# TensorE accounting of the softmax-exponential semaphore across the pipelined head tiles of the mixer

A Trainium2 kernel in raw Bass, reviewed for correctness before it was run.

## The reference

~~~python
import math
import jax, jax.numpy as jnp
from jax import lax
import numpy as np
D_MODEL = 1024
BATCH = 1
SEQ = 512
DEPTH = 2
HEAD_DIM = 64
N_DIFF = 4
DIFF_V = 2 * HEAD_DIM
N_FOX = 8
N_SB = 8
N_BRANCH = 3
D_FF = 2816
Q_BLOCK = 128
EPS = 1e-6
SUBLN_EPS = 1e-5
A_QK = N_DIFF * 2 * HEAD_DIM
W_A = N_DIFF * DIFF_V
W_B = N_FOX * HEAD_DIM
W_C = N_SB * HEAD_DIM
IN_SIZES = (A_QK, A_QK, W_A, W_B, W_B, W_B, N_FOX, W_C, W_C, W_C, N_BRANCH * D_MODEL)
N_IN = 9 * 512 + N_FOX + N_BRANCH * D_MODEL
kernel_name = "hybrid_diff_fox_stickbreak_macaron"
def _rmsnorm(x, g, eps=EPS):
    x32 = x.astype(jnp.float32)
    y = x32 * lax.rsqrt(jnp.mean(x32 * x32, axis=-1, keepdims=True) + eps)
    return (y * g.astype(jnp.float32)).astype(x.dtype)
def _swiglu(x, w1, w3, w2):
    return (jax.nn.silu(x @ w1) * (x @ w3)) @ w2
def _alibi_slopes(n_heads):
    return jnp.asarray([2.0 ** (-8.0 * (h + 1) / n_heads) for h in range(n_heads)], jnp.float32)
def _sweep(block_fn, seq):
    out = lax.map(block_fn, jnp.arange(seq // Q_BLOCK))
    nb, b, h, qb, e = out.shape
    return out.transpose(1, 0, 3, 2, 4).reshape(b, nb * qb, h * e)
def _diff_attention(q, k, v, lq1, lk1, lq2, lk2, subln_g, lam_init):
    b, s = q.shape[:2]
    q = q.reshape(b, s, N_DIFF, 2, HEAD_DIM)
    k = k.reshape(b, s, N_DIFF, 2, HEAD_DIM)
    v = v.reshape(b, s, N_DIFF, DIFF_V)
    f32 = jnp.float32
    lam = (jnp.exp(jnp.sum(lq1.astype(f32) * lk1.astype(f32)))
           - jnp.exp(jnp.sum(lq2.astype(f32) * lk2.astype(f32))) + lam_init)
    slopes = _alibi_slopes(N_DIFF)[:, None, None, None]
    scale = 1.0 / math.sqrt(HEAD_DIM)
    key_pos = jnp.arange(s)
    def block(i):
        qb = lax.dynamic_slice_in_dim(q, i * Q_BLOCK, Q_BLOCK, axis=1)
        dist = (i * Q_BLOCK + jnp.arange(Q_BLOCK))[:, None] - key_pos[None, :]
        logits = (jnp.einsum('bqhcd,bkhcd->bhcqk', qb, k).astype(f32) * scale
                  - slopes * dist.astype(f32))
        logits = jnp.where(dist >= 0, logits, -jnp.inf)
        p = jax.nn.softmax(logits, axis=-1)
        attn = p[:, :, 0] - lam * p[:, :, 1]
        return jnp.einsum('bhqk,bkhe->bhqe', attn.astype(v.dtype), v)
    o = _sweep(block, s).reshape(b, s, N_DIFF, DIFF_V)
    o = _rmsnorm(o, subln_g, SUBLN_EPS) * (1.0 - lam_init)
    return o.reshape(b, s, W_A)
def _forgetting_attention(q, k, v, f_logit, f_bias):
    b, s = q.shape[:2]
    q = q.reshape(b, s, N_FOX, HEAD_DIM)
    k = k.reshape(b, s, N_FOX, HEAD_DIM)
    v = v.reshape(b, s, N_FOX, HEAD_DIM)
    f32 = jnp.float32
    log_f = jax.nn.log_sigmoid(f_logit.astype(f32) + f_bias.astype(f32))
    c = jnp.cumsum(log_f, axis=1).transpose(0, 2, 1)
    scale = 1.0 / math.sqrt(HEAD_DIM)
    key_pos = jnp.arange(s)
    def block(i):
        qb = lax.dynamic_slice_in_dim(q, i * Q_BLOCK, Q_BLOCK, axis=1)
        cq = lax.dynamic_slice_in_dim(c, i * Q_BLOCK, Q_BLOCK, axis=2)
        dist = (i * Q_BLOCK + jnp.arange(Q_BLOCK))[:, None] - key_pos[None, :]
        logits = (jnp.einsum('bqhd,bkhd->bhqk', qb, k).astype(f32) * scale
                  + cq[..., :, None] - c[..., None, :])
        logits = jnp.where(dist >= 0, logits, -jnp.inf)
        p = jax.nn.softmax(logits, axis=-1)
        return jnp.einsum('bhqk,bkhe->bhqe', p.astype(v.dtype), v)
    return _sweep(block, s)
def _stick_breaking_attention(q, k, v):
    b, s = q.shape[:2]
    q = q.reshape(b, s, N_SB, HEAD_DIM)
    k = k.reshape(b, s, N_SB, HEAD_DIM)
    v = v.reshape(b, s, N_SB, HEAD_DIM)
    f32 = jnp.float32
    scale = 1.0 / math.sqrt(HEAD_DIM)
    key_pos = jnp.arange(s)
    def block(i):
        qb = lax.dynamic_slice_in_dim(q, i * Q_BLOCK, Q_BLOCK, axis=1)
        dist = (i * Q_BLOCK + jnp.arange(Q_BLOCK))[:, None] - key_pos[None, :]
        strict = dist > 0
        z = jnp.einsum('bqhd,bkhd->bhqk', qb, k).astype(f32) * scale
        log_keep = jnp.where(strict, jax.nn.log_sigmoid(-z), 0.0)
        later = lax.cumsum(log_keep, axis=3, reverse=True) - log_keep
        w = jnp.where(strict, jnp.exp(jax.nn.log_sigmoid(z) + later), 0.0)
        return jnp.einsum('bhqk,bkhe->bhqe', w.astype(v.dtype), v)
    return _sweep(block, s)
def setup_inputs(seed: int = 0) -> dict:
    key = jax.random.key(seed)
    ks = jax.random.split(key, 24)
    f32 = jnp.float32
    def nrm(k, shape, fan_in):
        return jax.random.normal(k, shape, f32) * fan_in ** -0.5
    def gain(k, shape):
        return 1.0 + 0.05 * jax.random.normal(k, shape, f32)
    return {
        "x": jax.random.normal(ks[0], (BATCH, SEQ, D_MODEL), f32),
        "ffn1_norm": gain(ks[1], (DEPTH, D_MODEL)),
        "ffn1_w1": nrm(ks[2], (DEPTH, D_MODEL, D_FF), D_MODEL),
        "ffn1_w3": nrm(ks[3], (DEPTH, D_MODEL, D_FF), D_MODEL),
        "ffn1_w2": nrm(ks[4], (DEPTH, D_FF, D_MODEL), D_FF),
        "mix_norm": gain(ks[5], (DEPTH, D_MODEL)),
        "w_in": nrm(ks[6], (DEPTH, D_MODEL, N_IN), D_MODEL),
        "forget_bias": jax.random.uniform(ks[7], (DEPTH, N_FOX), f32, 1.0, 4.0),
        "diff_lq1": 0.1 * jax.random.normal(ks[8], (DEPTH, HEAD_DIM), f32),
        "diff_lk1": 0.1 * jax.random.normal(ks[9], (DEPTH, HEAD_DIM), f32),
        "diff_lq2": 0.1 * jax.random.normal(ks[10], (DEPTH, HEAD_DIM), f32),
        "diff_lk2": 0.1 * jax.random.normal(ks[11], (DEPTH, HEAD_DIM), f32),
        "diff_subln": gain(ks[12], (DEPTH, DIFF_V)),
        "proj_a": nrm(ks[13], (DEPTH, W_A, D_MODEL), W_A),
        "proj_b": nrm(ks[14], (DEPTH, W_B, D_MODEL), W_B),
        "proj_c": nrm(ks[15], (DEPTH, W_C, D_MODEL), W_C),
        "w_out": nrm(ks[16], (DEPTH, D_MODEL, D_MODEL), D_MODEL),
        "ffn2_norm": gain(ks[17], (DEPTH, D_MODEL)),
        "ffn2_w1": nrm(ks[18], (DEPTH, D_MODEL, D_FF), D_MODEL),
        "ffn2_w3": nrm(ks[19], (DEPTH, D_MODEL, D_FF), D_MODEL),
        "ffn2_w2": nrm(ks[20], (DEPTH, D_FF, D_MODEL), D_FF),
        "final_norm": gain(ks[21], (D_MODEL,)),
    }
def reference(x, ffn1_norm, ffn1_w1, ffn1_w3, ffn1_w2, mix_norm, w_in, forget_bias,
              diff_lq1, diff_lk1, diff_lq2, diff_lk2, diff_subln, proj_a, proj_b, proj_c,
              w_out, ffn2_norm, ffn2_w1, ffn2_w3, ffn2_w2, final_norm):
    split_idx = np.cumsum(IN_SIZES)[:-1].tolist()
    h = x
    b, s, _ = x.shape
    for l in range(DEPTH):
        h = h + 0.5 * _swiglu(_rmsnorm(h, ffn1_norm[l]), ffn1_w1[l], ffn1_w3[l], ffn1_w2[l])
        u = _rmsnorm(h, mix_norm[l])
        z = u @ w_in[l]
        (a_q, a_k, a_v, b_q, b_k, b_v, b_f, c_q, c_k, c_v, g) = jnp.split(z, split_idx, axis=-1)
        lam_init = 0.8 - 0.6 * math.exp(-0.3 * l)
        o_a = _diff_attention(a_q, a_k, a_v, diff_lq1[l], diff_lk1[l], diff_lq2[l],
                              diff_lk2[l], diff_subln[l], lam_init)
        o_b = _forgetting_attention(b_q, b_k, b_v, b_f, forget_bias[l])
        o_c = _stick_breaking_attention(c_q, c_k, c_v)
        gates = jax.nn.sigmoid(g.reshape(b, s, N_BRANCH, D_MODEL))
        m = (gates[:, :, 0] * (o_a @ proj_a[l])
             + gates[:, :, 1] * (o_b @ proj_b[l])
             + gates[:, :, 2] * (o_c @ proj_c[l]))
        h = h + m @ w_out[l]
        h = h + 0.5 * _swiglu(_rmsnorm(h, ffn2_norm[l]), ffn2_w1[l], ffn2_w3[l], ffn2_w2[l])
    return _rmsnorm(h, final_norm)
_drawn_inputs = setup_inputs
def setup_inputs(seed=0):
    import zlib
    import numpy as np
    out = dict(_drawn_inputs(seed))
    spreads = {}
    factors = {'diff_lq1': 3.531, 'diff_lk2': 3.203}
    for name, (base, spread) in spreads.items():
        noise = np.random.default_rng([zlib.crc32(name.encode()), seed]).standard_normal(out[name].shape)
        drawn = base * np.exp(spread * noise) if base else spread * noise
        out[name] = __import__('jax').numpy.asarray(drawn.astype(out[name].dtype))
    for name, factor in factors.items():
        out[name] = (out[name] * factor).astype(out[name].dtype)
    return out
~~~

## The kernel before

This version deadlocked:

~~~text
DeadlockException: Deadlock detected!
simulate(): machine quiescent with 42 timeline(s) still parked — deadlock:
  core 0 I-12771: parked on DeviceAcquire { device: Engine { engine: Pool, component: WAIT_STAGE }, role: OTHER, parts: DeviceParts { mask: 65535, mode: 0 } }
  core 0 I-12788: parked on SemWait { wait: SyncWait { sync_type: semaphore, id: 108, ant_name: Some("w_set"), wait_mode: sem_ge_reg, wait_value: None, wait_reg: Some("SP_tmp_82") }, receive_overhead_ns: 0 }
  core 0 I-138: parked on SemWait { wait: SyncWait { sync_type: semaphore, id: 130, ant_name: Some("forget_mm"), wait_mode: sem_ge_imm, wait_value: Some(2), wait_reg: None }, receive_overhead_ns: 35 }
  core 0 I-140: parked on DeviceAcquire { device: Engine { engine: Pool, component: WAIT_STAGE }, role: OTHER, parts: DeviceParts { mask: 65535, mode: 0 } }
  core 0 I-142: parked on DeviceAcquire { device: Engine { engine: Pool, component: WAIT_STAGE }, role: OTHER, parts: DeviceParts { mask: 65535, mode: 0 } }
  core 0 I-144: parked on DeviceAcquire { device: Engine { engine: Pool, component: WAIT_STAGE }, role: OTHER, parts: DeviceParts { mask: 65535, mode: 0 } }
  core 0 I-1538: parked on DeviceAcquire { device: Engine { engine: PE, component: WAIT_STAGE }, role: OTHER, parts: DeviceParts { mask: 65535, mode: 0 } }
[cut]
~~~

Parts that the change does not touch are left out, as marked.

~~~python
from contextlib import ExitStack, contextmanager
import math
import numpy as np
import concourse.bass as bass
from concourse import mybir
F32 = mybir.dt.float32
F32R = mybir.dt.float32r
BF16 = mybir.dt.bfloat16
F16 = mybir.dt.float16
ACT = mybir.ActivationFunctionType
ALU = mybir.AluOpType
AX_X = mybir.AxisListType.X
P = 128
D_MODEL, SEQ, DEPTH, D_FF = 1024, 512, 2, 2816
HEAD = 64
N_DIFF, N_FOX, N_SB = 4, 8, 8
EPS, SUBLN_EPS = 1e-6, 1e-5
ND = D_MODEL // P
NF = D_FF // P
NQ = SEQ // P
NT = 4
SCALE = 1.0 / math.sqrt(HEAD)
LN_EXP = "natural_log_exp_and_others"
NEG = -1.0e30
UNIT = 8
SLOTS = 3
QK_TILES = 18
FFN_A_UNITS = 2 * NF + 1
W2_UNITS = 3
HEAD_UNITS = 9
TAIL_UNITS = 9
OUT_UNITS = ND + 1
LAYER_UNITS = 2 * (FFN_A_UNITS + W2_UNITS * ND) + HEAD_UNITS * NT + TAIL_UNITS * ND // 2 + OUT_UNITS
N_UNITS = DEPTH * LAYER_UNITS
assert LAYER_UNITS % SLOTS == 0 and FFN_A_UNITS % SLOTS == 0 and OUT_UNITS % SLOTS == 0
Q_OFF = [P * i * (i + 1) // 2 for i in range(NQ)]
K_OFF = [P * (j * NQ - j * (j - 1) // 2) for j in range(NQ)]
TRI = P * NQ * (NQ + 1) // 2
PT_OFF = K_OFF[:-1] + [K_OFF[-1] + P]
PT_SIZE = TRI + P
WIDE = 2 * P
V_COLS = 3 * 2 * SEQ
GAINS = 3 * DEPTH + 1
P_GAIN = 0
P_SUBLN = P_GAIN + GAINS * ND
P_FB = P_SUBLN + DEPTH
P_WF = P_FB + DEPTH
P_END = P_WF + DEPTH * ND * N_FOX
C_IDENT, C_ONES, C_SEL = 0, P, 2 * P
C_MASK = C_SEL + N_FOX + N_DIFF
C_EPS = C_MASK + 4
C_END = C_EPS + 2
R_IDENT, R_CAUSAL, R_STRICT, R_NEGTRI, R_NEGONES, ROUNDED = 0, 1, 2, 3, 4, 5
IN_BF16 = R_NEGTRI
TAIL_ORDER = (1, 2, 0)
ALIBI_L, ALIBI_R = 4 * N_FOX, 5 * N_FOX
def lam_init(layer):
    return 0.8 - 0.6 * math.exp(-0.3 * layer)
class Counts:
# ... lines 60 to 66 left out
    def value(self, sem, ahead=0):
        if self.base[sem] is None:
            self.base[sem] = self.eng.snap(self.reg[sem])
        return self.base[sem] + (self.more[sem] + ahead)
    def skip(self, sem, n=1):
        self.more[sem] += n
    def next(self, sem, n=1):
# ... lines 74 to 94 left out
def trunk(nc, x, stream, params, lambdas, const, const_r, const_b, out):
    ctx = ExitStack()
    with ctx:
        def sb(name, cols, dt=F32):
            return ctx.enter_context(nc.sbuf_tensor(name, [P, cols], dt))
        O_HI, O_LO = 0, 3 * NT * SEQ
        QK = 2 * O_LO
        PT_HI = QK + QK_TILES * SEQ
        PT_LO = PT_HI + PT_SIZE
        AREA = PT_LO + PT_SIZE
        assert AREA >= NF * 2 * SEQ
        M_HI, M_LO = QK, QK + ND * SEQ
# ... lines 107 to 158 left out
        ps = ctx.enter_context(nc.psum_tensor("ps", [P, 8, SEQ], F32))
# ... lines 160 to 165 left out
        def sem(name):
            return ctx.enter_context(nc.semaphore(name))
# ... lines 168 to 205 left out
        max_set = sem("max_set")
        exp_set = sem("exp_set")
        prob_set = sem("prob_set")
        probs_turned = sem("probs_turned")
# ... lines 210 to 227 left out
        m_set = sem("m_set")
        y_set = sem("y_set")
        stored = sem("stored")
        block = ctx.enter_context(nc.Block())
        @block.sync
        def _(sp):
            half = ND * SEQ // 2
            sp.dma_start(par[:], params).then_inc(x_landed[0], 16)
            sp.dma_start(cst[:], const).then_inc(x_landed[0], 16)
            sp.dma_start(h[:, 0:half], x[:, 0:half]).then_inc(x_landed[0], 16)
            counts = Counts(sp, [w_set])
            def load(unit, k):
                sp.dma_start(w_raw[:, k * UNIT * P:(k + 1) * UNIT * P], stream[unit, :, :]).then_inc(landed[k], 16)
            load(0, 0)
            sp.dma_start(h[:, half:], x[:, half:]).then_inc(x_landed[1], 16)
            load(1, 1)
            load(2, 2)
            sp.dma_start(scratch[:, 0:ROUNDED * P], const_r).then_inc(small_landed, 16)
            sp.dma_start(scratch[:, 1024:1024 + 2 * SEQ], const_b).then_inc(small_landed, 16)
            sp.dma_start(scratch[:, 5 * SEQ:6 * SEQ], lambdas).then_inc(small_landed, 16)
            with counts.turns(0, N_UNITS // SLOTS) as i:
                for k in range(SLOTS):
                    sp.wait_ge(w_set, counts.next(w_set))
                    sp.dma_start(w_raw[:, k * UNIT * P:(k + 1) * UNIT * P],
                                 stream[bass.ds(i * SLOTS + SLOTS + k, 1), :, :].rearrange("a p n -> p (a n)")
                                 ).then_inc(landed[k], 16)
            for d in range(ND):
                sp.wait_ge(y_set, d + 1)
                sp.dma_start(out[:, d * SEQ:(d + 1) * SEQ], tile(d)).then_inc(stored, 16)
            sp.wait_ge(stored, 16 * ND)
            for k in range(SLOTS):
                sp.wait_ge(landed[k], 16 * (N_UNITS // SLOTS + 1))
        @block.gpsimd
        def _(pool):
            for layer in range(DEPTH):
                pool.wait_ge(forget_mm, layer + 1)
                pool.memset(q_rest(2, 0)[half(1), :].bitcast(F32), 0.0).then_inc(pads_set, 1)
                pool.wait_ge(pads_set, 4 * layer + 1)
                pool.memset(q_rest(2, 1)[half(0), :].bitcast(F32), 0.0).then_inc(pads_set, 1)
                for n, part in enumerate((PT_HI, PT_LO)):
                    pool.wait_ge(pads_set, 4 * layer + 2 + n)
                    zeros = area[:, part + PT_OFF[-1] - P:part + PT_OFF[-1]]
                    pool.memset(zeros.bitcast(F32), 0.0).then_inc(pads_set, 1)
        @block.tensor
        def _(pe):
            c = Counts(pe, [w_set, u_set, acc_set, rstd_set, up_set, g_set, h_set, wf_set, staged,
                            rows_set, qk_set, v_set, exp_set, prob_set, pt_set, o_sq, o_rstd, o_norm,
                            o_whole_set, o_set, tail_read, m_set, pads_set])
            def three(dst, hi, lo, x_hi, x_lo, start, stop, **kw):
                pe.matmul(dst, hi, x_hi, start=start, stop=False, **kw)
                pe.matmul(dst, hi, x_lo, start=False, stop=False, **kw)
                return pe.matmul(dst, lo, x_hi, start=False, stop=stop, **kw)
            def u(k):
                return u_hi[:, k * SEQ:(k + 1) * SEQ], u_lo[:, k * SEQ:(k + 1) * SEQ]
            def u_unit(bank, k, part=(0, UNIT), first=False):
                if part[0] == 0:
                    pe.wait_ge(w_set, c.next(w_set))
                for b in range(*part):
                    if first:
                        pe.wait_ge(u_set, c.next(u_set))
                    last = three(ps[:, bank, :], slot(w_hi, k, b), slot(w_lo, k, b), *u(b),
                                 start=b == 0, stop=b == UNIT - 1)
                return last
            def sum_of_squares():
                pe.wait_ge(acc_set, c.next(acc_set, ND))
                pe.matmul(ps[:, 7, :], ones, acc, start=True, stop=True).then_inc(ms_set, 1)
            def ffn():
                pe.wait_ge(up_set, c.next(up_set))
                u_unit(0, 0, first=True).then_inc(unit_done, 1)
                sum_of_squares()
                u_unit(1, 1).then_inc(unit_done, 2)
                c.skip(w_set)
                with c.turns(0, NF // 3) as _i:
                    for f in range(3):
                        pe.wait_ge(up_set, c.next(up_set))
                        pair = (f + 1) % 3
                        u_unit(2 * pair, 2 * f % SLOTS).then_inc(unit_done, 1)
                        u_unit(2 * pair + 1, (2 * f + 1) % SLOTS).then_inc(unit_done, 1)
                pe.wait_ge(rstd_set, c.next(rstd_set))
                with c.turns(0, ND // 2) as _i:
                    for d in range(2):
                        pe.wait_ge(h_set, c.next(h_set))
                        for k in range(W2_UNITS):
                            pe.wait_ge(w_set, c.next(w_set))
                            for b in range(min(UNIT, NF - k * UNIT)):
                                f = k * UNIT + b
                                if f == 0:
                                    pe.wait_ge(g_set, c.peek(g_set, NF - 3))
                                elif f >= NF - 3:
                                    pe.wait_ge(g_set, c.peek(g_set, f + 1))
                                last = three(ps[:, 6 + d, :], slot(w_hi, k, b), slot(w_lo, k, b),
                                             g_hi(f), g_lo(f), start=f == 0, stop=f == NF - 1)
                            last.then_inc(unit_done, 1)
                c.skip(g_set, NF)
            def forget():
                pe.wait_ge(const_set, 2)
                pe.wait_ge(wf_set, c.next(wf_set))
                for k in range(ND):
                    at = PT_HI + k * P
                    last = three(ps[:, AUX, :], area[:, at:at + P], area[:, at + ND * P:at + ND * P + P], *u(k),
                                 start=k == 0, stop=k == ND - 1)
                last.then_inc(forget_mm, 1)
                pe.wait_ge(rstd_set, c.next(rstd_set))
            def scores(branch, hd):
                pe.wait_ge(rows_set, c.next(rows_set))
                if hd == 0:
                    pe.wait_ge(qk_set, c.next(qk_set, 2))
                elif branch == 0:
                    pe.wait_ge(exp_set, c.next(exp_set, NQ))
                for i in range(NQ):
                    pe.matmul(ps[:, SB0 + i, i * P:(i + 1) * P], ident_b, causal_b, start=True, stop=True)
                for i in range(NQ):
                    n, m = max(WIDE, (i + 1) * P), slice(i * P, (i + 1) * P)
                    dst = ps[:, SB0 + i, 0:n]
                    pe.matmul(dst, q_twice(branch, hd)[:, m], k_both(branch, hd)[:, 0:n], start=False, stop=False,
                              skip_group_check=True)
                    pe.matmul(dst, q_rest(branch, hd)[:, m], k_bias(branch, hd)[:, 0:n], start=False, stop=True,
                              skip_group_check=True).then_inc(score_set, 1)
            def turn_probs(buf):
                for i in range(NQ):
                    pe.wait_ge(prob_set, c.next(prob_set))
                    for j in range(i + 1):
                        at = Q_OFF[i] + j * P
                        last = pe.transpose(ps[:, SB0 + j, (i - j) * P:(i - j + 1) * P], prob[buf][:, at:at + P], ident)
                last.then_inc(probs_turned, 1)
            def turn_values(st):
                for j in range(NQ):
                    last = pe.transpose(ps[:, AUX, j * P:(j + 1) * P], tile(st)[:, j * P:(j + 1) * P], ident)
                last.then_inc(turned, 1)
            def wide_keys(j):
                n = max(WIDE, (NQ - j) * P)
                end = PT_OFF[j] + (NQ - j) * P
                return n, area[:, PT_HI + end - n:PT_HI + end], area[:, PT_LO + end - n:PT_LO + end]
            def weighted_whole():
                pe.wait_ge(v_set, c.next(v_set))
                pe.wait_ge(o_whole_set, c.next(o_whole_set))
                for j in range(NQ):
                    pe.wait_ge(pt_set, c.next(pt_set))
                    n, w_hi_j, w_lo_j = wide_keys(j)
                    last = three(ps[:, OB, SEQ - n:SEQ], val_block(0, 0, j), val_block(0, 1, j), w_hi_j, w_lo_j,
                                 start=j == 0, stop=j == NQ - 1)
                last.then_inc(o_mm, 1)
            def weighted(branch, hd, before=True):
                if hd == 0:
                    pe.wait_ge(v_set, c.next(v_set))
                if (branch, hd) != (2, 0):
                    pe.wait_ge(o_whole_set, c.next(o_whole_set))
                elif before:
                    pe.wait_ge(o_norm, c.next(o_norm))
                for j in range(NQ):
                    pe.wait_ge(pt_set, c.next(pt_set))
                    n, w_hi_j, w_lo_j = wide_keys(j)
                    v = val_block(branch, hd, j)
                    pe.matmul(ps[:, OB, SEQ - n:SEQ], v, w_hi_j, start=j == 0, stop=False)
                    last = pe.matmul(ps[:, OB, SEQ - n:SEQ], v, w_lo_j, start=False, stop=j == NQ - 1)
                last.then_inc(o_mm, 1)
            def stick_scores(hd):
                if hd == 0:
                    pe.wait_ge(qk_set, c.next(qk_set, 2))
                k = k_both(2, hd)
                for j in range(NQ):
                    pe.matmul(stick_bank(j)[:, 0:P], ident_b, strict_b, start=True, stop=True)
                for j in range(NQ):
                    m, n = slice(j * P, (j + 1) * P), max(WIDE, (NQ - j) * P)
                    dst = ps[:, SB0 + j, 0:n]
                    pe.matmul(dst, k[:, m], q_twice(2, hd)[:, SEQ - n:], start=False, stop=False,
                              skip_group_check=True)
                    pe.matmul(dst, k[:, m], q_rest(2, hd)[:, SEQ - n:], start=False, stop=True,
                              skip_group_check=True).then_inc(score_set, 1)
            def stick_sums():
                for i in range(NQ):
                    pe.wait_ge(pt_set, c.next(pt_set))
                    n, *parts = wide_keys(i)
                    for j in range(i + 1):
                        width = max(WIDE, (NQ - j) * P)
                        for part in parts:
                            last = pe.matmul(ps[:, SB0 + j, width - n:width], negtri_r if i == j else negones_r,
                                             part, start=False, stop=i == NQ - 1, skip_group_check=True)
                        if i == NQ - 1:
                            last.then_inc(stick_set, 1)
            def diff_norm(bank=AUX):
                pe.wait_ge(o_sq, c.next(o_sq))
                pe.matmul(ps[:, bank, :], ones, tile(7), start=True, stop=True).then_inc(o_ms, 1)
            def unit(k, first_block=0, end=UNIT, first=False, before=True):
                if first_block == 0 and (k > 1 or k == 0 and before):
                    pe.wait_ge(staged, c.next(staged, 1 if k else 2))
                last = u_unit(k % 2, k % SLOTS, (first_block, end), first)
                if end == UNIT:
                    last.then_inc(unit_done, 1)
            def rest_of_tile(unit):
                unit(0, 0, 3)
                turn_values(0)
                unit(0, 3)
                turn_probs(1)
                unit(1, 0, 2)
                weighted(1, 1)
                scores(0, 0)
                unit(1, 2, 7)
                scores(0, 1)
                unit(1, 7)
            def heads(before):
                if before:
                    rest_of_tile(unit)
                    unit(2)
                    turn_probs(0)
                    unit(3, 0, 3)
                    weighted_whole()
                    unit(3, 3, 5)
                    diff_norm()
                else:
                    unit(0, first=True, before=False)
                    sum_of_squares()
                    forget()
                    unit(1)
                    unit(2)
                    unit(3, 0, 5)
                    pe.wait_ge(pads_set, c.next(pads_set, 4))
                stick_scores(0)
                unit(3, 5)
                unit(4, 0, 6)
                if before:
                    pe.wait_ge(o_rstd, c.next(o_rstd))
                turn_values(0)
                stick_sums()
                unit(4, 6)
                unit(5, 0, 3)
                weighted(2, 0, before)
                stick_scores(1)
                unit(5, 3)
                unit(6, 0, 7)
                stick_sums()
                unit(6, 7)
                unit(7, 0, 4)
                weighted(2, 1)
                scores(1, 0)
                turn_values(1)
                unit(7, 4)
                unit(8, 0, 2)
                turn_probs(0)
                unit(8, 2)
                weighted(1, 0)
                scores(1, 1)
                c.skip(exp_set, 3 * NQ)
            def mixer():
                heads(False)
                for _t in range(1, NT):
                    heads(True)
                def gate(k, first_block=0, end=UNIT):
                    last = u_unit(k, k, (first_block, end))
                    if end == UNIT:
                        last.then_inc(unit_done, 1)
                rest_of_tile(gate)
                pe.wait_ge(v_set, c.peek(v_set))
                gate(2, 0, 5)
                turn_probs(0)
                gate(2, 5, 7)
                weighted_whole()
                gate(2, 7)
                diff_norm(SB0)
                c.skip(o_rstd)
                c.skip(o_norm)
                tail()
                c.skip(o_set, 3 * NT)
            def branch_products(k0, b0, banks, waits):
                for n, branch in enumerate(TAIL_ORDER):
                    if n == 0:
                        pe.wait_ge(o_set, c.peek(o_set, 3 * NT - 1))
                    if branch == 0:
                        pe.wait_ge(o_set, c.peek(o_set, 3 * NT))
                    pe.wait_ge(tail_read, c.peek(tail_read, waits[n]))
                    for k in range(NT):
                        b = b0 + n * NT + k
                        s, b = (k0 + b // UNIT) % SLOTS, b % UNIT
                        if b == 0:
                            pe.wait_ge(w_set, c.next(w_set))
                        at = (branch * NT + k) * SEQ
                        last = three(ps[:, banks[n], :], slot(w_hi, s, b), slot(w_lo, s, b),
                                     area[:, O_HI + at:O_HI + at + SEQ], area[:, O_LO + at:O_LO + at + SEQ],
                                     start=k == 0, stop=k == NT - 1)
                        if b == UNIT - 1 or k == NT - 1:
                            last.then_inc(unit_done if b == UNIT - 1 else proj_mm, 1)
            def tail():
                def products():
                    branch_products(0, 0, (5, 6, 3), (9, 2, 3))
                    branch_products(1, 4, (7, 4, 5), (7, 12, 12 + 1))
                def gates(before):
                    for k in range(3):
                        pe.wait_ge(tail_read, c.peek(tail_read, before + k))
                        u_unit(k, k).then_inc(unit_done, 1)
                with c.turns(0, ND // 2 - 1) as _i:
                    products()
                    gates(10)
                    gates(12 + 4)
                    c.skip(tail_read, 12)
                products()
                gates(10)
                c.skip(tail_read, 12)
                def out_blocks(d, blocks):
                    for b in blocks:
                        if d == 0:
                            pe.wait_ge(m_set, c.next(m_set))
                        last = three(ps[:, 6 + d % 2, :], slot(w_hi, d % SLOTS, b), slot(w_lo, d % SLOTS, b),
                                     area[:, M_HI + b * SEQ:M_HI + (b + 1) * SEQ],
                                     area[:, M_LO + b * SEQ:M_LO + (b + 1) * SEQ], start=b == 0, stop=b == UNIT - 1)
                    return last
                for d in range(2):
                    pe.wait_ge(h_set, c.next(h_set))
                    pe.wait_ge(tail_read, c.peek(tail_read, (2, 7)[d]))
                    pe.wait_ge(w_set, c.next(w_set))
                    out_blocks(d, range(UNIT - 1))
                for d in range(2):
                    out_blocks(d, (UNIT - 1,)).then_inc(unit_done, 1)
                for d in range(2, ND):
                    pe.wait_ge(h_set, c.next(h_set))
                    pe.wait_ge(w_set, c.next(w_set))
                    out_blocks(d, range(UNIT)).then_inc(unit_done, 1 if d < ND - 1 else 2)
                c.skip(w_set)
            with c.turns(0, DEPTH) as _l:
                ffn()
                mixer()
                ffn()
            sum_of_squares()
        SQ = tile(5)
        def times(gain):
            return par[:, bass.ds(gain, 1)]
        wf_bank = area[:, PT_HI:PT_HI + 2 * ND * P]
        def neg_max(buf, i):
            return stat[:, 4 * buf + i:4 * buf + i + 1]
        def total(buf, i):
            return stat[:, 8 + 4 * buf + i:9 + 4 * buf + i]
        def inverse(buf, i):
            return stat[:, 16 + 4 * buf + i:17 + 4 * buf + i]
        def wf_source(layer, k):
            at = P_WF + layer * (ND * N_FOX) + k * N_FOX
            return par[:, bass.ds(at, N_FOX)].unsqueeze(1).broadcast_to([P, P // N_FOX, N_FOX])
        def keys(part, j):
            return area[:, part + PT_OFF[j]:part + PT_OFF[j] + (NQ - j) * P]
        def key_block(buf, j):
            return prob[buf][:, K_OFF[j]:K_OFF[j] + (NQ - j) * P]
        def query_block(buf, i):
            return prob[buf][:, Q_OFF[i]:Q_OFF[i] + (i + 1) * P]
        def half_tile(hd):
            return ps[:, AUX, :].rearrange("p (j e) -> p j e", j=NQ)[:, :, hd * HEAD:(hd + 1) * HEAD]
        def half_val(branch, hd, part):
            at = HEAD * (hd ^ part)
            return val(branch, hd).rearrange("p (j e) -> p j e", j=NQ)[:, :, at:at + HEAD]
        @block.scalar
        def _(act):
            c = Counts(act, [*landed, unit_done, act_done, h_set, ms_set, gate_in, hid_set, forget_in,
                             staged, turned, score_set, max_set, probs_turned, sp_set, stick_set, o_mm, o_ms,
                             o_whole_set, o_norm, tail_read, m_mid])
            def hi(dst, src):
                return act.activation(dst, src, ACT.Copy)
            def split(k, after=True):
                if after:
                    act.wait_ge(unit_done, c.next(unit_done))
                act.wait_ge(landed[k], c.next(landed[k], 16))
                hi(w_hi[:, k * UNIT * P:(k + 1) * UNIT * P], w_raw[:, k * UNIT * P:(k + 1) * UNIT * P]
                   ).then_inc(w_hi_set, 1)
            def u_part(at, gain):
                act.activation(u_hi[:, bass.ds(at, SEQ)], h[:, bass.ds(at, SEQ)], ACT.Copy, scale=times(gain)
                               ).then_inc(u_hi_set, 1)
            def follow(at, gain):
                act.wait_ge(h_set, c.next(h_set))
                u_part(at, gain)
                act.activation(SQ, h[:, bass.ds(at, SEQ)], ACT.Square).then_inc(sq_set, 1)
            def norm():
                act.preload_act_table_set(LN_EXP)
                act.wait_ge(ms_set, c.next(ms_set))
                act.activation(rstd[:], ps[:, 7, :], ACT.Ln, bias=cst[:, C_EPS:C_EPS + 1],
                               scale=1.0 / D_MODEL).then_inc(act_done, 1)
                act.wait_ge(act_done, c.next(act_done))
                act.activation(rstd[:], rstd[:], ACT.Exp, scale=-0.5).then_inc(rstd_set, 1)
            def hidden(at, k0, k1):
                split(k0)
                act.wait_ge(gate_in, c.next(gate_in))
                act.activation(tile(2), tile(0), ACT.Silu).then_inc(gate_out, 1)
                split(k1)
                act.wait_ge(hid_set, c.next(hid_set))
                hi(area[:, bass.ds(at, SEQ)], tile(3)).then_inc(g_hi_set, 1)
            def ffn(gain):
                norm()
                act.preload_act_table(ACT.Silu)
                hidden(0, 0, 1)
                split(2)
                with c.turns(0, NF // 3) as i:
                    for f in range(3):
                        hidden(i * (6 * SEQ) + (f + 1) * (2 * SEQ), 2 * f % SLOTS, (2 * f + 1) % SLOTS)
                with c.turns(0, ND // 2) as i:
                    for d in range(2):
                        for k in range(W2_UNITS):
                            split(k)
                        follow((i * 2 + d) * SEQ, gain + (i * 2 + d))
            def forget(layer):
                for k in range(ND):
                    dst = wf_bank[:, k * P:(k + 1) * P].rearrange("p (r n) -> p r n", n=N_FOX)
                    last = hi(dst, wf_source(layer, k))
                last.then_inc(wf_hi_set, 1)
                norm()
                split(0)
                qk_hi(2, 0, 0)
                act.wait_ge(forget_in, c.next(forget_in))
                act.activation(tile(2), tile(3), ACT.Abs).then_inc(act_done, 1)
                act.wait_ge(act_done, c.next(act_done))
                act.activation(tile(2), tile(2), ACT.Exp, scale=-1.0).then_inc(act_done, 1)
                act.wait_ge(act_done, c.next(act_done))
                act.activation(tile(2), tile(2), ACT.Ln, bias=1.0).then_inc(forget_out, 1)
                act.wait_ge(forget_in, c.next(forget_in))
                hi(run_rounded, tile(4)).then_inc(forget_out, 1)
            def key_bias():
                act.wait_ge(forget_in, c.next(forget_in))
                for branch in (1, 0):
                    for hd in range(2):
                        hi(k_bias(branch, hd)[half(1 - hd), :], tile(6)[half(1 - hd), :])
            def qk_hi(branch, which, k, takes=1):
                act.wait_ge(staged, c.next(staged, takes))
                for hd in range(2):
                    src = tile(k % 2)[half(hd), :]
                    if which == 0:
                        hi(q_twice(branch, hd)[half(1 - hd), :], src)
                        last = hi(q_twice(branch, hd)[half(hd), :], src)
                    else:
                        last = hi(k_both(branch, hd)[half(hd), :], src)
                        if branch != 2:
                            last = hi(k_bias(branch, hd)[half(hd), :], src)
                last.then_inc(qk_hi_set, 1)
            def exps(buf, i):
                c.skip(score_set)
                act.wait_ge(max_set, c.next(max_set))
                act.activation(query_block(buf, i), ps[:, SB0 + i, 0:(i + 1) * P], ACT.Exp,
                               bias=neg_max(buf, i), accum_out=total(buf, i)).then_inc(exp_set, 1)
            def turned_hi(j):
                if j == 0:
                    act.wait_ge(probs_turned, c.next(probs_turned))
                hi(keys(PT_HI, j), ps[:, SB0 + j, 0:(NQ - j) * P]).then_inc(pt_hi_set, 1)
            def stick_logs(step):
                if step < NQ:
                    act.wait_ge(score_set, c.next(score_set))
                    act.activation(key_block(0, step), stick_bank(step), ACT.Abs).then_inc(act_done, 1)
                if 0 <= step - 1 < NQ:
                    act.wait_ge(act_done, c.next(act_done))
                    k = key_block(0, step - 1)
                    act.activation(k, k, ACT.Exp, scale=-1.0).then_inc(act_done, 1)
# ... lines 671 to 811 left out
            def mixer(layer, gain):
# ... lines 813 to 816 left out
                rest_of_tile(NT, project=False)
                c.skip(staged)
                turned_hi(0)
                turned_hi(1)
# ... lines 821 to 832 left out
                def mixed_hi(at):
                    c.skip(tail_read, 3)
                    act.wait_ge(m_mid, c.next(m_mid))
                    hi(area[:, bass.ds(at, SEQ)], tile(4)).then_inc(m_hi_set, 1)
# ... lines 837 to 852 left out
                split(2)
            c.skip(h_set, 2)
            c.skip(tail_read, 9)
            for k in range(2):
                act.wait_ge(x_landed[k], 16 * (3 - 2 * k))
# ... lines 858 to 877 left out
        def _(dve):
            c = Counts(dve, [w_hi_set, unit_done, vec_done, h_set, sq_set, acc_set, u_hi_set, rstd_set, gate_out,
                             gate_in, up_set, g_hi_set, wf_hi_set, forget_mm, forget_in, forget_out, qk_hi_set,
                             v_hi_set, score_set, exp_set, log_set, pt_hi_set, o_rstd, o_norm, o_rest_set, o_hi_set,
                             proj_mm, tail_read, m_mid, m_hi_set, prob_set, qk_set])
            def lo(dst, src, hi_part):
# ... lines 884 to 903 left out
            def hidden(at, pair, k0, k1):
                a, b, e, v = tile(0), tile(1), tile(2), tile(3)
                dve.wait_ge(unit_done, c.next(unit_done))
                dve.tensor_tensor(a, ps[:, 2 * pair, :], rstd[:], ALU.mult).then_inc(gate_in, 1)
                c.skip(gate_in)
                split(k0)
                dve.wait_ge(unit_done, c.next(unit_done))
# ... lines 911 to 935 left out
            def forget(layer):
# ... lines 937 to 968 left out
                dve.scalar_tensor_tensor(neg, soft, mask(3), neg, ALU.mult, ALU.add).then_inc(forget_in, 1)
                c.skip(forget_in)
            def stage(k, scale):
                take(k, scale)
# ... lines 973 to 982 left out
            def qk_lo(branch, which, k):
# ... lines 984 to 990 left out
                last.then_inc(qk_set, 1)
                c.skip(qk_set)
            def rows(head, branch, hd):
                o = half(1 - hd)
# ... lines 995 to 999 left out
            def share_out(buf, i, done):
                dve.wait_ge(exp_set, c.next(exp_set))
                dve.reciprocal(inverse(buf, i), total(buf, i)).then_inc(vec_done, 1)
                dve.wait_ge(vec_done, c.next(vec_done))
                q = query_block(buf, i)
                dve.tensor_scalar(q, q, inverse(buf, i), None, ALU.mult).then_inc(done, 1)
                c.skip(done)
            def difference(i, layer):
                dve.wait_ge(vec_done, c.peek(vec_done, 0))
                dve.wait_ge(exp_set, c.next(exp_set))
                dve.reciprocal(inverse(1, i), total(1, i)).then_inc(vec_done, 1)
                dve.wait_ge(vec_done, c.next(vec_done))
# ... lines 1012 to 1019 left out
            def stick_softplus(j):
                c.skip(score_set)
                dve.wait_ge(log_set, c.next(log_set))
                k = key_block(1, j)
# ... lines 1024 to 1167 left out
            def gates(splits=True):
                for k in range(3):
# ... lines 1170 to 1173 left out
                    dve.tensor_tensor(tile(6 * (k % 2)), ps[:, k, :], rstd[:], ALU.mult).then_inc(tail_read, 1)
                    c.skip(tail_read)
                    if splits:
                        split(k)
# ... lines 1178 to 1231 left out
            dve.sem_inc(tail_read, 9)
            c.skip(up_set, 3)
            c.skip(h_set, 2)
            c.skip(tail_read, 9)
            dve.memset(acc, 0.0).then_inc(vec_done, 1)
            dve.wait_ge(vec_done, c.next(vec_done))
# ... lines 1238 to 1334 left out
def small_params(a):
    p = np.zeros((P, P_END), np.float32)
    gains = []
    for n in range(DEPTH):
        gains += [a["ffn1_norm"][n], a["mix_norm"][n], a["ffn2_norm"][n]]
        p[:, P_SUBLN + n] = a["diff_subln"][n]
        p[:, P_FB + n] = np.tile(a["forget_bias"][n], P // N_FOX)
# ... lines 1342 to 1346 left out
def lambda_rows(a):
    rows = [a[f"diff_l{x}{m}"][n] for x in "qk" for n in range(DEPTH) for m in (1, 2)]
    return np.tile(np.concatenate(rows)[None, :], (P, 1))
def kernel(**inputs):
# ... lines 1351 to 1362 left out
    aps = [nc.dram_tensor(name, v.shape, F32, kind="ExternalInput").ap() for name, v in arrays.items()]
    out = nc.dram_tensor("out", (P, ND * SEQ), F32, kind="ExternalOutput").ap()
# ... lines 1365 to 1368 left out
~~~

## The change

Each head tile runs four softmax heads, and each head raises `exp_set` by `NQ`. The last two heads of a tile, `scores(0, 0)` and `scores(0, 1)`, are issued by `rest_of_tile` during the next tile or during the gate units. The change splits the skipped counts to match that order: `2 * NQ` at the end of `heads` for the two forgetting heads, and `NQ` at the end of `rest_of_tile` for the second differential head. The wait in `scores(0, 1)` then asks for the exponentials of `scores(0, 0)`, which frees the score banks.

~~~diff
--- before.py
+++ after.py
@@ -424,8 +424,9 @@
                 scores(0, 0)
                 unit(1, 2, 7)
                 scores(0, 1)
                 unit(1, 7)
+                c.skip(exp_set, NQ)
             def heads(before):
                 if before:
                     rest_of_tile(unit)
                     unit(2)
@@ -466,9 +467,9 @@
                 turn_probs(0)
                 unit(8, 2)
                 weighted(1, 0)
                 scores(1, 1)
-                c.skip(exp_set, 3 * NQ)
+                c.skip(exp_set, 2 * NQ)
             def mixer():
                 heads(False)
                 for _t in range(1, NT):
                     heads(True)
~~~

## The check

The check is the build for the chip, then a run in the instruction-level simulator with its race detector on. The run must end, and the outputs must be finite and agree with the reference within bounds. The ways it can end:

A. it passes
B. a data race: two accesses to the same memory (SBUF, PSUM or DRAM) that nothing orders, a PSUM bank conflict among them
C. a semaphore race: a wait that different increments can meet, or an increment or clear that is not ordered with a wait and can change what the wait sees
D. deadlock or hang: instructions wait on each other for ever, whether the build finds the cycle, the simulator stops, or the run times out
E. NaN or inf turns up in an output or on the way
F. wrong values: finite, but they differ from the reference by more than the check allows
G. a read of memory that was never written or still holds another tile's data, or an access out of bounds
H. the build refuses the kernel: no space, an operand or instruction that the hardware rules do not allow, or a check of the builder such as low-precision accumulation
I. the chip stops the program with an error

## The review, before the run

**`exp_set`, the changed counter.** `exps` raises it once per query block, in ACT program order. By the first `scores(0, 1)`, heads (1,0), (1,1) and (0,0) have been issued, so 12 increments can arrive.
- Before the change, `heads(False)` skipped 12 and the wait asked for 16. The missing four come only after `scores(0, 1)` itself, which explains the deadlock.
- Now the skip is 8, the wait asks for 12, and the new skip brings the count to 16. `heads` then takes it to 24, and the later waits are 28, 44 and 60.
- The last `rest_of_tile(gate)` ends at 64, which is 16 × `NT`. The DEPTH loop stays aligned.
- The wait is also sufficient for the banks. `exps` waits for `max_set`, so both readers of a score bank are finished.

**Other TensorE counts per layer.**
- `o_rstd` and `o_norm`: three waits plus one skip each, 4. Safe.
- `qk_set`: 6 per tile. `v_set`: 3 per tile. `o_whole_set`: 4 per tile. `pads_set`: 4 per layer. Safe.
- `tail_read`: 12 skipped in each of 4 turns, with a lead of 9 from `dve.sem_inc(tail_read, 9)`. Consistent.
- Weight units in the tail: 3 + 3·9 + 6 = 36, which matches `TAIL_UNITS * ND // 2`.

**Score banks and probability buffers.** `scores(0, 0)` follows `weighted(1, 1)`, whose four `pt_set` waits release the banks filled by `turn_probs(1)`. Bank 2 is guarded before `gate(2, 0, 5)` by `pe.wait_ge(v_set, c.peek(v_set))`. Both look sound.

**`staged`, the place that deserves the least trust.** It tells TensorE that VectorE has taken a unit out of bank `k % 2` into `tile(k % 2)`.
- There are nine projection units per tile. ACT's `takes` argument and its final `c.skip(staged)` point to one increment per unit, or 36 per layer.
- TensorE uses `staged` only in `unit`. `heads(False)` consumes 7, because units 0 and 1 do not wait. Each of the three `heads(True)` consumes 2 + 7 = 9. The total is 34.
- `gate` waits for no `staged`, and `mixer` skips none, although it does skip `o_rstd`, `o_norm` and `o_set`.

First consequence, in layer 0: the last `rest_of_tile(gate)` writes bank 0 in `gate(0, 0, 3)`, and `turn_values(0)` then reads `tile(0)`. Unit 8 used that bank and that tile, and nothing visible orders VectorE's take of unit 8 before either access. The `w_set` wait for gate 0 concerns slot 0, last used by unit 6. `weighted(1, 0)` and `scores(1, 1)` wait for `pt_set` and `rows_set`, which need not follow that take. `unit(0)` carries an explicit wait of 2 for the same hazard.

Second consequence, in layer 1: TensorE's base is 34 while the semaphore holds 36. `unit(2)` asks for 35 and `unit(3)` for 36, so both pass at once. `unit(2)` restarts bank 0 with `start=b == 0` while VectorE's take of unit 0 is unordered. The waits between them (`acc_set`, `const_set`, `wf_set`, `rstd_set`, `w_set`) all stem from work that precedes the take. Later units wait for the take four units back, not two.

"PSUM — Partial Sum Buffer" in the Trainium skill says that TensorE writing while VectorE reads the same bank and quadrant is an error which the hardware does not arbitrate. A race detector should report either place. Only hidden VectorE ordering could close the first; the second is a count mismatch in visible TensorE code.

**Deadlock again.** The earlier run stopped at the first `rest_of_tile`, so later tiles, the gate overlap and the tail have not run in this form. `unit(1, 7)` signals `unit_done` only after `scores(0, 1)`. ACT must therefore finish the (0,0) exponentials, and VectorE the maxima they wait for, before waiting for that unit. Their order is hidden.

**Numerics, shapes and build.** Nothing here changes; only wait values differ.

Chances: A 24%, B 43%, C 4%, D 16%, E 2%, F 8%, G 2%, H 0.5%, I 0.5%.

Forecast: B.

## The result

The version failed with a data race.

~~~text
PsumBankConflict: PSUM bank conflict (core 0): DVE READ(ps) and the earlier PE WRITE(ps) both use PSUM bank 0, partitions 0-31, and nothing orders them: the earlier instruction is PE instruction #3208 and engine DVE is only synchronized with PE instructions through #3181. Two engines may not access one 2048-byte PSUM bank within the same 32-partition quadrant at the same time, reads included and whether or not their bytes overlap (here partitions 0-127 on PE and 0-127 on DVE): the bank is one single-ported RAM per partition and the hardware does not arbitrate. On trn2 the NEFF runs to completion and NRT reports TRAINIUM_NC_ERROR_TYPE_PSUM_COLLISION (NRT_EXEC_COMPLETED_WITH_ERR, code 1004), a colliding read can return corrupted data and a colliding Activation or DVE write is mostly dropped; measured for every pairing of a PE write, an Activation read or write and a DVE read or write in one block, clean across quadrants and across banks. Order the two with a semaphore wait, or put them on different banks. (neuron-cc's scheduler fences such pairs, in a pass concourse does not run; Tile serializes the accesses to each PSUM bank.)
Prior Instruction I-3340 :  PE Matmult out=[dt.float32@ps_set:[[4096, 128], [1, 512]]] in=[dt.float32r@u_hi_set+1024:[[4096, 128], [1, 512]], dt.float32r@w_hi_set+256:[[3072, 128], [1, 128]]] start_tensor_calc=False stop_tensor_calc=False tile_size=(128, 128) tile_position=(0, 0) 
Current Instruction I-11192 : DVE TensorScalarPtr wait:S[unit_done]>=R[DVE_tmp_11189] out=[dt.float32@scratch_set:[[4096, 128], [1, 512]]] in=[dt.float32@ps_set:[[4096, 128], [1, 512]], 1, dt.float32@rstd_set:[[512, 128], [1, 512]]] op0=AluOpType.mult reverse0=False op1=AluOpType.mult reverse1=False apply_transpose=False is_tensor_scalar_addr=False is_scalar_tensor_tensor=True is_tensor_tensor_scan=False negate_second_output=False  update:S[staged]++1
  Fil
~~~

## The repair

A later version passed the same check. Against the failing version:

~~~diff
--- before.py
+++ after.py
@@ -468,18 +468,20 @@
                 unit(8, 2)
                 weighted(1, 0)
                 scores(1, 1)
                 c.skip(exp_set, 2 * NQ)
             def mixer():
                 heads(False)
                 for _t in range(1, NT):
                     heads(True)
                 def gate(k, first_block=0, end=UNIT):
+                    if (k, first_block) == (0, 0):
+                        pe.wait_ge(staged, c.next(staged, 2))
                     last = u_unit(k, k, (first_block, end))
                     if end == UNIT:
                         last.then_inc(unit_done, 1)
                 rest_of_tile(gate)
                 pe.wait_ge(v_set, c.peek(v_set))
                 gate(2, 0, 5)
                 turn_probs(0)
                 gate(2, 5, 7)
                 weighted_whole()
~~~

## Why

**The fault.** TensorE writes gate unit 0 into PSUM bank 0 without waiting for VectorE to take projection unit 8 out of that bank. In `heads`, units pass through `unit`, which contains `pe.wait_ge(staged, c.next(staged, 1 if k else 2))`. When the same `rest_of_tile` runs for the last time, it gets `gate` instead. In the failing version `gate` goes straight to `u_unit(k, k, (first_block, end))`, with no wait on `staged`.

**Placing the message.** The numbers in the report fit a count of TensorE's matmuls and transposes alone, with waits left out.

- First `ffn()` of layer 0: 44 up units of 24, plus 1 for `sum_of_squares`, plus 8 × 22 × 3 = 528. That is 1585.
- `heads(False)`: 371. Each `heads(True)`: 415, three times 1245. The running total is 3201.
- `gate(0, 0, 3)` follows. Its seventh matmul, the first of block 2, is number 3208. The operands agree: `u_hi_set+1024` is block 2, and `w_hi_set+256` is slot 0, block 2.
- After `unit(8, 2)` the fourth tile issues only `weighted(1, 0)` (8) and `scores(1, 1)` (12). The last matmul of unit 8 is therefore 3201 − 20 = 3181, the other number in the report.

The VectorE instruction waits for `unit_done` and then raises `staged`: it is the take of unit 8 in layer 0's fourth tile. Its wait orders it after #3181 and says nothing about the gate matmuls behind that. In the other direction TensorE passes the waits in `weighted(1, 0)` and `scores(1, 1)` and the `w_set` wait of gate 0. The report shows that none of them follows the take.

**Relation to the change.** The missing wait was already in the version before. That version asked for 16 increments of `exp_set` in the first `scores(0, 1)`, when only 12 could arrive, so it stopped before any gate. The new skips let the run go through three `heads(True)` tiles and reach the gate. The `exp_set` lines did not cause this race, and the version that passed keeps them.

**The repair.** It has one effective pair of lines, the `(k, first_block) == (0, 0)` test and `pe.wait_ge(staged, c.next(staged, 2))`. TensorE has consumed 7 + 3 × 9 = 34 counts by then. The two more bring it to 36, which is nine units in each of four tiles. Units 7 and 8 are then both taken, so bank 0 is free for gate 0 and bank 1 for gate 1. `turn_values(0)`, which reads `tile(0)`, is also behind the take. The test keeps `gate(0, 3)` from waiting a second time.

This is a cure, not a silencing: the wait is on the event that frees the bank. It also ends TensorE's layer count at 36, so layer 1 no longer begins two counts low. The diff holds nothing unrelated.

**Not settled.** VectorE's program is largely left out, so what delayed the take cannot be seen. One increment of `staged` per unit is inferred, though the passing repair agrees with it. The drift in layer 1 and the unordered read of `tile(0)` follow from the count; no run reported either.

## On a chip

Yes: the tool message and the Trainium skill's "PSUM — Partial Sum Buffer" page both say that TensorE writing and VectorE reading one bank and quadrant together is not arbitrated, ends with status 1004 and can corrupt the read. Even without an overlap in time, gate 0 starts with `start=b == 0` and can replace unit 8's sums before they are taken; this rests on the code.

## The review in hindsight

The forecast was right, and its first consequence names the very pair in the report: `gate(0, 0, 3)` writing bank 0 against VectorE's take of unit 8. The deciding step was to total `staged` over a layer, 34 consumed against an expected 36, and to notice that `gate` had no counterpart to the wait in `unit`. It then went through the `w_set`, `pt_set` and `rows_set` waits between unit 8 and gate 0 and judged that they need not follow the take; it did not name the `v_set` and `o_whole_set` waits in `weighted(1, 0)`, which the report shows do not order it either.

One statement was too strong. The second consequence is called "a count mismatch in visible TensorE code", yet only the 34 is visible; the 36 depends on VectorE increments in lines left out. The layer 1 collision remains not run, since the check stopped in layer 0.

## What to carry to other kernels

When a shared schedule takes a function as an argument, compare every wait in one function with the other: a bank's release must be awaited by whoever writes the bank next. Total each semaphore's consumption over a whole outer trip against its increments; a shortfall points at a missing wait or skip and lets the next trip's waits pass early, while a skip makes up the total without itself waiting for anything. After a deadlock is repaired, review the code beyond the old stopping point as new, because the stopped run did not exercise it.
